# A change to a kernel

A Trainium2 kernel in raw Bass. Each change is traced through the code before it is run; then its result is given, and at the end why.

## The inputs

From the reference program:

~~~python
D_MODEL = 1024
BATCH = 1
SEQ = 256
DEPTH = 1
C_CONV = D_MODEL
K_CONV = 31
HEAD_DIM = 64
N_HEADS = D_MODEL // HEAD_DIM
N_KV_HEADS = N_HEADS // 8
GROUP = N_HEADS // N_KV_HEADS
WINDOW = 128
Q_BLOCK = 128
N_EXPERTS = 32
TOP_K = 4
D_FF = D_MODEL
SWIGLU_LIMIT = 7.0
SWIGLU_ALPHA = 1.702
MOE_BLOCK = 128
EPS = 1e-5
N_GLU = 2 * C_CONV
N_Q = N_HEADS * HEAD_DIM
N_KV = N_KV_HEADS * HEAD_DIM
N_GATE = 2 * D_MODEL
N_IN = N_GLU + N_Q + 2 * N_KV + N_GATE
kernel_name = "hybrid_conformer_swa_sink_alibi_moe"
_drawn_inputs = setup_inputs
def setup_inputs(seed: int = 0) -> dict:
    key = jax.random.key(seed)
    ks = jax.random.split(key, 26)
    f = jnp.float32
    nrm = lambda k, shape, s: jax.random.normal(k, shape, f) * s
    D, F, E = D_MODEL, D_FF, N_EXPERTS
    return {
        "x": nrm(ks[0], (BATCH, SEQ, D), 1.0),
        "g_mix": 1.0 + nrm(ks[1], (D,), 0.05),
        "w_in": nrm(ks[2], (D, N_IN), D ** -0.5),
        "b_in": nrm(ks[3], (N_IN,), 0.02),
        "conv_w": nrm(ks[4], (K_CONV, C_CONV), K_CONV ** -0.5),
        "conv_b": nrm(ks[5], (C_CONV,), 0.02),
        "conv_ln_g": 1.0 + nrm(ks[6], (C_CONV,), 0.05),
        "conv_ln_b": nrm(ks[7], (C_CONV,), 0.02),
        "w_conv_out": nrm(ks[8], (C_CONV, D), C_CONV ** -0.5),
        "b_conv_out": nrm(ks[9], (D,), 0.02),
        "attn_sinks": nrm(ks[10], (N_HEADS,), 0.5),
        "w_attn_out": nrm(ks[11], (N_Q, D), N_Q ** -0.5),
        "b_attn_out": nrm(ks[12], (D,), 0.02),
        "w_out": nrm(ks[13], (D, D), D ** -0.5),
        "g_ffn": 1.0 + nrm(ks[14], (D,), 0.05),
        "w_router": nrm(ks[15], (D, E), D ** -0.5),
        "b_router": nrm(ks[16], (E,), 0.01),
        "w_gate": nrm(ks[17], (E, D, F), D ** -0.5),
        "b_gate": nrm(ks[18], (E, F), 0.02),
        "w_up": nrm(ks[19], (E, D, F), D ** -0.5),
        "b_up": nrm(ks[20], (E, F), 0.02),
        "w_down": nrm(ks[21], (E, F, D), F ** -0.5),
        "b_down": nrm(ks[22], (E, D), 0.02),
        "g_final": 1.0 + nrm(ks[23], (D,), 0.05),
    }
def setup_inputs(seed=0):
    import zlib
    import numpy as np
    out = dict(_drawn_inputs(seed))
    spreads = {}
    factors = {'conv_ln_b': 3.074, 'b_gate': 6.501, 'b_up': 8.0, 'b_down': 6.139}
    for name, (base, spread) in spreads.items():
        noise = np.random.default_rng([zlib.crc32(name.encode()), seed]).standard_normal(out[name].shape)
        drawn = base * np.exp(spread * noise) if base else spread * noise
        out[name] = __import__('jax').numpy.asarray(drawn.astype(out[name].dtype))
    for name, factor in factors.items():
        out[name] = (out[name] * factor).astype(out[name].dtype)
    return out
~~~

## The kernel

This version passes the check below. Parts that the changes do not touch are left out, as marked.

~~~python
import concourse.bass as bass
from concourse import mybir
from contextlib import ExitStack
P = 128
D = 1024
T = 256
TT = T // P
C = D // P
KTAPS = 31
HD = 64
NH = 16
GROUP = 8
NE = 32
TOPK = 4
CAP = 64
# ... lines 16 to 24 left out
SLOTS = 12
PIECE = 2048
COLS = PIECE // C
KPP = PIECE // D
N_GLU, N_Q, N_KV = 2 * D, D, 2 * 2 * HD
GLU_COLS = [off + COLS * i for i in range(D // COLS) for off in (0, D)]
IN_COLS = GLU_COLS + [N_GLU + COLS * i for i in range((N_Q + N_KV + 2 * D) // COLS)]
# ... lines 32 to 34 left out
KV_PIECE = N_GLUP + N_QP
GATE0 = KV_PIECE + 1
NO = D // COLS
NW = D // (P * KPP)
CONV0 = NZ
ATTN0 = NZ + NO
# ... lines 41 to 49 stand in the diff
                  ("conv_ln_b", D), ("b_conv_out", D), ("b_attn_out", D), ("g_ffn", D)):
    VEC[_name] = (_row, _n // P)
    _row += _n // P
VROWS = _row
def build(nc, t_in, out):
# ... lines 55 to 57 left out
    X = mybir.AxisListType.X
    ctx = ExitStack()
    with ctx:
        def sb(name, shape, dt=f32):
            return ctx.enter_context(nc.sbuf_tensor(name, shape, dt))
        def sem(name):
            return ctx.enter_context(nc.semaphore(name))
        ring = sb("ring", [P, SLOTS, PIECE])
        x = sb("x_tok", [P, TT, D])
        xh = sb("x_normed", [P, TT, D])
        hT = sb("hT", [P, C, T])
        u = sb("u_padded", [P, C, KTAPS - 1 + T])
        cv = sb("conv_out", [P, C, T])
        gates = sb("gates", [P, 2 * C, T])
        qT = sb("qT", [P, C, T])
        kpad = sb("kT_zero_padded", [P, 4, T])
# ... lines 74 to 79 left out
        cw = attn[:, P:P + C * KTAPS].rearrange("p (c k) -> p c k", c=C)
        spare = sb("spare_piece", [P, PIECE])
        sigb = sb("glu_sigmoid", [P, 2, 2, T])
        vecs = sb("vectors", [P, VROWS])
# ... lines 84 to 89 stand in the diff
        ndist = sb("minus_distance", [P, 2 * P])
        iota = sb("slot_iota", [P, 2, CAP])
        sinks = sb("sinks", [P, NH])
# ... lines 93 to 99 stand in the diff
        sneg = sb("softmax_minus_max", [P, 2, 2, 4])
        ssum = sb("softmax_sum", [P, 2, 2, 4])
        ssnk = sb("softmax_sink", [P, 2, 2, 4])
# ... lines 103 to 113 left out
        def over(t, off, *dims):
            flat = t[:].rearrange("p a b -> p (a b)") if len(t.shape) == 3 else t[:]
            n = 1
            for d in dims:
                n *= d
            ap = flat[:, off:off + n]
            if len(dims) == 2:
                ap = ap.rearrange("p (a b) -> p a b", a=dims[0])
            if len(dims) == 3:
                ap = ap.rearrange("p (a b c) -> p a b c", a=dims[0], b=dims[1])
            return ap
        cen = cv
        sq = over(u, 0, C, T)
        glu_work = sigb[:].rearrange("p a b c -> p (a b c)")
        ln_means, ln_stds, ln_rstds, ln_sums = (glu_work[:, k * T:(k + 1) * T] for k in range(4))
        oT = qT
        hfT = cv
        rt = over(kpad, 0, 6 * TT, NE).rearrange("p (k t) e -> p k t e", k=6)
        wT = vT[0:NE, :]
# ... lines 133 to 149 stand in the diff
        pos, blockno, eids, zero96, enum = (over(kpad, 96, 96), over(kpad, 192, EXTRA), over(kpad, 208, EXTRA),
                                            over(kpad, 224, 96), over(kpad, 320, NE))
        bank = [ctx.enter_context(nc.psum_tensor(f"bank{i}", [P, 512], f32)) for i in range(8)]
        Y = [[bank[2 * t + h] for h in range(2)] for t in range(TT)]
        A, B, G, DN = bank[4], bank[5], bank[6], bank[7]
        ROUTER_BANKS = ((0, 1), (2, 7))
        x_loaded, vecs_loaded, small_loaded, k_swapped = sem("x_loaded"), sem("vecs_loaded"), sem("small_loaded"), sem("k_swapped")
        bgu_loaded, bdown_loaded, gfin_loaded, out_stored = sem("bgu_loaded"), sem("bdown_loaded"), sem("gfin_loaded"), sem("out_stored")
        moe_full = [sem(f"moe_full{i}") for i in range(MSLOTS)]
        further_full = [sem(f"further_full{i}") for i in range(MPE)]
        slot_full = [sem(f"slot_full{i}") for i in range(SLOTS)]
        piece_done = sem("piece_done")
        consts = sem("consts")
        u_zero, u_ready = sem("u_zero"), sem("u_ready")
        squares, squares_dve, stds = sem("squares"), sem("squares_dve"), sem("stds")
        z_out, gates_on = sem("z_out"), sem("gates_on")
        ln_sq, ln_std, ln_sig = sem("ln_sq"), sem("ln_std"), sem("ln_sig")
        exps, pt_out, ot_out = sem("exps"), sem("pt_out"), sem("ot_out")
        vecsT, cwT, xTp = sem("vecsT"), sem("cwT"), sem("xTp")
        vtr, s_done, pt_done, pv_done, ln_mean, ln_var = (sem("vtr"), sem("s_done"), sem("pt_done"), sem("pv_done"),
                                                          sem("ln_mean"), sem("ln_var"))
        hfT_done, logit_done, rank_done = sem("hfT_done"), sem("logit_done"), sem("rank_done")
        dve = sem("dve_step")
        vecs_out, cw_out, xh_ready, hT_ready, v_out = sem("vecs_out"), sem("cw_out"), sem("xh_ready"), sem("hT_ready"), sem("v_out")
        taps = sem("taps")
# ... lines 175 to 180 stand in the diff
        le_exp, rstd_ready = sem("le_exp"), sem("rstd_ready")
        n_ready, ov_ready, ov_step = sem("n_ready"), sem("ov_ready"), sem("ov_step")
        sel_ready, gathered, xg_out, xT_done, xT_ready = sem("sel_ready"), sem("gathered"), sem("xg_out"), sem("xT_done"), sem("xT_ready")
# ... lines 184 to 190 stand in the diff
            return ring[:, n % SLOTS, :].rearrange("p (c n) -> p c n", c=C)
        def by_rows(n):
            return ring[:, n % SLOTS, :].rearrange("p (k n) -> p k n", k=KPP)
        def arrived(eng, n, later=0):
            eng.wait_ge(slot_full[n % SLOTS], 16 * (n // SLOTS + 1) + 16 * later)
# ... lines 196 to 210 left out
        def _(sp):
# ... lines 212 to 232 left out
            def load(m, e, j):
                sp.dma_start(moe_slot(m), piece_of(e, j)).then_inc(moe_full[m % MSLOTS], 16)
            def first_piece(m, free, value):
                sp.wait_ge(free, value)
                load(m, m // MPE, m % MPE)
# ... lines 238 to 241 left out
            first_piece(SLOTS + 3, pt_done, 12)
            first_piece(SLOTS + 4, pv_done, 4)
            for m in range(1, 8):
                first_piece(m, piece_done, FRONT + m - SLOTS + 1)
# ... lines 246 to 251 stand in the diff
                        continue
                    sp.wait_ge(piece_done, b * MPE + (FRONT + j - MSLOTS + 1))
                    load(r * MPE + j, b, j)
            blocks(sp, expert_pieces)
            sp.wait_ge(n_ready, 1)
            n_blocks = sp.value_load(nblk_i[0:1, 0:1], min_val=NE, max_val=NBLK)
            with sp.If(NE < n_blocks):
                sp.wait_ge(ov_ready, 1)
                sp.wait_ge(piece_done, FRONT + NE * MPE)
                with sp.Fori(NE, NBLK) as b:
                    with sp.If(b < n_blocks):
                        e = sp.value_load(eid_i[0:1, bass.ds(b - NE, 1)], min_val=0, max_val=NE - 1)
                        for j in range(MPE):
# ... lines 265 to 273 stand in the diff
            def step(ins):
                own[0] += 1
                ins.then_inc(consts, 1)
                pool.wait_ge(consts, own[0])
# ... lines 278 to 283 left out
            pool.memset(kpad[:], 0.0).then_inc(k_zeroed, 1)
            pool.dma_start(sinks[:], t_in["attn_sinks"].partition_broadcast(P)).then_inc(small_loaded, 16)
            pool.dma_start(brt[:], t_in["b_router"].partition_broadcast(P)).then_inc(small_loaded, 16)
            pool.dma_start(wrt[:], t_in["w_router"].rearrange("(c p) e -> p c e", p=P)).then_inc(small_loaded, 16)
# ... lines 288 to 310 left out
            for i in range(N_GLUP // 2):
                pool.wait_ge(z_out, 2 * i + 2)
                pool.tensor_tensor(u[:, 2 * i:2 * i + 2, KTAPS - 1:], u[:, 2 * i:2 * i + 2, KTAPS - 1:],
                                   sigb[:, i % 2], ALU.mult).then_inc(u_ready, 1)
# ... lines 315 to 320 stand in the diff
                act.dma_start(vrows[row:row + n, :], t_in[name].rearrange("(c p) -> c p", p=P)).then_inc(vecs_loaded, 16)
            act.dma_start(cwrows, t_in["conv_w"]).then_inc(vecs_loaded, 16)
            act.wait_ge(consts, 3)
            act.preload_act_table(ACT.Sqrt)
            act.wait_ge(x_loaded, 16)
            act.activation(xh[:, 0, :], x[:, 0, :], ACT.Square, accum_out=ss[:, 0, 0:1]).then_inc(squares, 1)
            act.wait_ge(squares, 1)
            act.wait_ge(squares_dve, 1)
            act.activation(std[:, 0, :], ss[:, 0, :], ACT.Sqrt, scale=1.0 / D, bias=eps[:, 0:1]).then_inc(stds, 1)
            act.wait_ge(vecs_out, 1)
            def evacuate(n, dst, func=ACT.Identity):
                act.wait_ge(piece_done, n + 1)
                for j in range(2):
                    last = act.activation(dst[j], bank[n % 3][:, j * T:(j + 1) * T], func,
                                          bias=vec("b_in", IN_COLS[n] // P + j))
                return last.then_inc(z_out, 1)
            for i in range(N_GLUP // 2):
# ... lines 338 to 340 left out
                act.wait_ge(piece_done, 2 * i + 2)
                for j in range(2):
                    last = act.activation(sigb[:, i % 2, j, :], bank[(2 * i + 1) % 3][:, j * T:(j + 1) * T], ACT.Sigmoid,
                                          bias=vec("b_in", IN_COLS[2 * i + 1] // P + j))
# ... lines 345 to 349 left out
            for g in range(2):
                rows = slice(g * HD, (g + 1) * HD)
                act.activation(kpad[rows, 3 * g, :], bank[KV_PIECE % 3][rows, 0:T], ACT.Identity,
                               bias=vec("b_in", IN_COLS[KV_PIECE] // P, rows))
            act.activation(vT[:], bank[KV_PIECE % 3][:, T:2 * T], ACT.Identity,
                           bias=vec("b_in", IN_COLS[KV_PIECE] // P + 1)).then_inc(z_out, 1)
# ... lines 356 to 358 left out
            def gate_piece(i):
                evacuate(GATE0 + i, [gates[:, 2 * i + j, :] for j in range(2)])
            def transposed_probs(q):
                if q >= 1:
                    act.wait_ge(pv_done, q)
                for k in range(3):
                    act.wait_ge(pt_done, 3 * q + k + 1)
                    act.activation(pt[:, k, :], bank[6 + k % 2][:], ACT.Copy).then_inc(pt_out, 1)
            def attention_out(q):
                act.wait_ge(pv_done, q + 1)
                for n in range(TT):
                    last = act.activation(oT[:, 2 * q:2 * q + 2, n * P:(n + 1) * P],
                                          bank[6 + n][:, 0:T].rearrange("p (c s) -> p c s", c=2), ACT.Copy)
                last.then_inc(ot_out, 1)
            def exponentials(q):
                act.wait_ge(s_masked, q + 1)
                for j in range(4):
                    for n, (lo, hi) in enumerate(((0, P), (P, 3 * P))):
                        act.activation(sc[:, q % 2, j, lo:hi], sc[:, q % 2, j, lo:hi], ACT.Exp, scale=SCALE,
                                       bias=sneg[:, q % 2, n, j:j + 1], accum_out=ssum[:, q % 2, n, j:j + 1])
                act.activation(ssnk[:, q % 2], ssnk[:, q % 2], ACT.Exp).then_inc(exps, 1)
# ... lines 380 to 407 stand in the diff
            for t in range(TT):
                act.wait_ge(xnew_ready, t + 1)
# ... lines 410 to 422 stand in the diff
            def moe_block(b, then_gather=True):
# ... lines 424 to 429 stand in the diff
                act.wait_ge(swT_done, b + 2)
                act.activation(swT, B[:, 0:T].rearrange("p (t s) -> p t s", t=TT), ACT.Copy).then_inc(swT_out, 1)
                act.wait_ge(piece_done, b * MPE + (FRONT + 3 * NW))
                act.activation(yb, DN[:], ACT.Copy).then_inc(yb_out, 1)
# ... lines 434 to 439 left out
            with act.If(NE < n_blocks):
                copy_xg(NE)
# ... lines 442 to 454 stand in the diff
            def step(ins):
                own[0] += 1
                ins.then_inc(dve, 1)
                dv.wait_ge(dve, own[0])
            dv.wait_ge(x_loaded, 16)
            dv.scalar_tensor_tensor(xh[:, 1, :], x[:, 1, :], 1.0, x[:, 1, :], ALU.mult, ALU.mult,
                                    accum_out=ss[:, 0, 1:2]).then_inc(squares_dve, 1)
# ... lines 462 to 466 left out
            for t in range(TT):
                dv.tensor_scalar(xh[:, t, :], x[:, t, :], rstd[:, 0, t:t + 1], None, ALU.mult).then_inc(xh_ready, 1)
            g0 = VEC["g_mix"][0]
            for i in range(4):
                dv.wait_ge(xTp, i + 1)
# ... lines 472 to 477 stand in the diff
            dv.wait_ge(small_loaded, 48)
            step(dv.tensor_scalar(sinks8[:], sinks[:], 1.0 / SCALE, None, ALU.mult))
            dv.wait_ge(cw_out, 1)
            with dv.Fori(0, C // 2) as i:
                dv.wait_ge(u_ready, i + 1)
                for k in range(KTAPS):
                    for j in range(2):
                        src = u[:, bass.ds(2 * i + j, 1), k:k + T].rearrange("p a t -> p (a t)")
                        dst = cv[:, bass.ds(2 * i + j, 1), :].rearrange("p a t -> p (a t)")
# ... lines 487 to 493 left out
            dv.wait_ge(taps, C * KTAPS)
            def mask_and_max(q):
                heads = slice(4 * q, 4 * q + 4)
                dv.wait_ge(s_done, q + 1)
                if q == 0:
                    dv.wait_ge(consts, 10)
                if q >= 2:
                    dv.wait_ge(pt_done, 3 * (q - 1))
                for j in range(4):
                    slope = SLOPES[4 * q + j] / SCALE
                    dv.scalar_tensor_tensor(sc[:, q % 2, j, 0:P], ndist[:, P:2 * P], slope,
                                            bank[3][:, j * P:(j + 1) * P], ALU.mult, ALU.add)
                    last = dv.scalar_tensor_tensor(sc[:, q % 2, j, P:3 * P], ndist[:], slope,
                                                   bank[4 + j // 2][:, (j % 2) * T:(j % 2 + 1) * T], ALU.mult, ALU.add)
                step(last)
                dv.reduce_max(smax[:, 0, :], sc[:, q % 2, :, 0:P], axis=X)
                step(dv.reduce_max(smax[:, 1, :], sc[:, q % 2, :, P:3 * P], axis=X))
                snk = sinks8[:, heads].unsqueeze(1).to_broadcast([P, 2, 4])
                step(dv.tensor_tensor(smax[:], smax[:], snk, ALU.max))
                step(dv.tensor_scalar(sneg[:, q % 2], smax[:], -SCALE, None, ALU.mult))
                snk = sinks[:, heads].unsqueeze(1).to_broadcast([P, 2, 4])
                dv.tensor_tensor(ssnk[:, q % 2], sneg[:, q % 2], snk, ALU.add).then_inc(s_masked, 1)
            def divide(q):
                dv.wait_ge(exps, q + 1)
                step(dv.tensor_tensor(ssum[:, q % 2], ssum[:, q % 2], ssnk[:, q % 2], ALU.add))
                step(dv.reciprocal(ssum[:, q % 2], ssum[:, q % 2]))
                for n, (lo, hi) in enumerate(((0, P), (P, 3 * P))):
                    last = dv.tensor_tensor(sc[:, q % 2, :, lo:hi], sc[:, q % 2, :, lo:hi],
                                            ssum[:, q % 2, n, :].unsqueeze(2).to_broadcast([P, 4, hi - lo]), ALU.mult)
                last.then_inc(p_ready, 1)
# ... lines 524 to 536 left out
                def step(ins):
                    own[0] += 1
                    ins.then_inc(ov_step, 1)
                    dv.wait_ge(ov_step, own[0])
# ... lines 541 to 570 left out
                dv.tensor_copy(eid_i[:], eids).then_inc(ov_ready, 1)
            dv.wait_ge(vtr, 1)
# ... lines 573 to 596 stand in the diff
            for i in range(1, NO):
                out_piece(0, i)
            for i in range(NO):
                out_piece(1, i)
                dv.wait_ge(y_out, NO + i + 1)
                dv.tensor_tensor(gates[:, 2 * i:2 * i + 2, :], gates[:, 2 * i:2 * i + 2, :],
# ... lines 603 to 613 stand in the diff
                for i in range(2):
                    dv.wait_ge(hfT_done, 2 * t + i + 1)
                    dv.tensor_tensor(hfT[:, 4 * i:4 * i + 4, t * P:(t + 1) * P],
# ... lines 617 to 632 stand in the diff
            fourth = m8[:, :, TOPK - 1:TOPK].to_broadcast([P, TT, NE])
            dv.tensor_tensor(eq, L, fourth, ALU.is_equal)
            step(dv.tensor_tensor(gt, L, fourth, ALU.is_gt))
# ... lines 636 to 646 left out
            dv.wait_ge(consts, 18)
# ... lines 648 to 664 left out
            def moe_block(b, then_gather=True):
# ... lines 666 to 679 left out
                dv.scalar_tensor_tensor(hidden, uclip, 1.0, gmin, ALU.add, ALU.mult).then_inc(act_ready, 1)
# ... lines 681 to 688 left out
            dv.tensor_scalar(nblk_i[:], nblk_f[:, 0:1], float(NE), None, ALU.add).then_inc(n_ready, 1)
            tokensT(0)
            dv.wait_ge(swT_done, 1)
            dv.tensor_copy(wT, bank[5][0:NE, 0:T]).then_inc(wT_out, 1)
# ... lines 693 to 696 left out
            with dv.If(NE < n_blocks):
                further_blocks()
                select(NE)
                tokensT(NE)
# ... lines 701 to 718 stand in the diff
            pe.wait_ge(vecs_loaded, 16 * (len(VEC) + 1))
            pe.transpose(bank[6][:, 0:VROWS], vrows, ident[0:VROWS, 0:VROWS]).then_inc(vecsT, 1)
            for c in range(C):
# ... lines 722 to 724 left out
            def transpose_x(banks, done):
                for i in range(4):
# ... lines 727 to 731 left out
                    last.then_inc(done, 1)
            pe.wait_ge(xh_ready, TT)
            transpose_x((0, 1, 2, 3), xTp)
            pe.wait_ge(hT_ready, 4)
            def project(n, src):
                arrived(pe, n)
                if n >= 3:
                    m = n - 3
                    if m < NZ:
                        pe.wait_ge(z_out, m + 1)
                    else:
                        pe.wait_ge(y_out, m - NZ + 1)
                w = by_cols(n)
                for j in range(2):
                    for c in range(C):
                        last = pe.matmul(bank[n % 3][:, j * T:(j + 1) * T], w[:, c, j * P:(j + 1) * P], src[:, c, :],
                                         start=(c == 0), stop=(c == C - 1))
                last.then_inc(piece_done, 1)
            def scores(q):
                if q == 0:
# ... lines 752 to 759 stand in the diff
                                         kpad[:, q // 2 * 2:q // 2 * 2 + 2, keys], start=True, stop=True)
                last.then_inc(s_done, 1)
            def turn_probs(q):
                pe.wait_ge(p_ready, q + 1)
                if q >= 1:
                    pe.wait_ge(ot_out, q)
                for k in range(3):
                    if k == 2:
                        pe.wait_ge(pt_out, 3 * q + 1)
                    for j in range(4):
                        last = pe.transpose(bank[6 + k % 2][:, j * P:(j + 1) * P],
                                            sc[:, q % 2, j, k * P:(k + 1) * P], ident[:])
                    last.then_inc(pt_done, 1)
            def attend(q):
                pe.wait_ge(pt_out, 3 * q + 3)
                kv = slice(q // 2 * HD, (q // 2 + 1) * HD)
                for dst, keys, k, start, stop in ((6, 0, 0, True, True), (7, 0, 1, True, False), (7, 1, 2, False, True)):
                    for par in range(2):
                        probs = pt[:, k, :].rearrange("p (c two s) -> p c two s", c=2, two=2)[:, :, par, :]
# ... lines 779 to 786 stand in the diff
            pe.wait_ge(vecs_out, 1)
            for t in range(TT):
# ... lines 789 to 819 stand in the diff
            project(CONV0 + 3, cen)
            pe.wait_ge(ot_out, 4)
            for i in range(NO):
                project(ATTN0 + i, oT)
# ... lines 824 to 834 stand in the diff
                for i in range(2):
                    for j in range(4):
                        c = 4 * i + j
                        last = pe.transpose(bank[ROUTER_BANKS[t][i]][:, j * P:(j + 1) * P],
                                            x[:, t, c * P:(c + 1) * P], ident[:])
                    last.then_inc(hfT_done, 1)
# ... lines 841 to 849 stand in the diff
            for i in range(NW):
                last = residual(1, i)
                last.then_inc(piece_done, 1)
                if i == 1:
# ... lines 854 to 867 stand in the diff
                    for h in range(2):
                        last = pe.matmul(G[h * CAP:(h + 1) * CAP, :], sel[:, t, :], xh[:, t, h * 512:(h + 1) * 512],
# ... lines 870 to 876 left out
            def scatter(ends=False):
                for t in range(TT):
                    for h in range(2):
                        rows = slice(h * CAP, (h + 1) * CAP)
                        last = pe.matmul(Y[t][h][:], swT[rows, t, :], yb[rows, :], start=False, stop=ends)
# ... lines 882 to 906 stand in the diff
                    pe.wait_ge(moe_full[m % MSLOTS], cycle * (16 * CYCLE * MPE // MSLOTS) + 16 * (m // MSLOTS + 1))
                    return moe_slot(m)
# ... lines 909 to 914 left out
            def moe_block(b, piece):
                first = isinstance(b, int) and b == 0
                then_gather = not (isinstance(b, int) and b == NE - 1)
                pe.wait_ge(xT_ready, b + 1)
                product(A, 0, piece, lambda c: xT[:, c % 4, c // 4, :], bgate)
                if first:
# ... lines 921 to 934 stand in the diff
                last.then_inc(actT_done, 1)
                if then_gather:
# ... lines 937 to 944 left out
            pe.wait_ge(xh_ready, 2 * TT)
# ... lines 946 to 980 left out
~~~

## The check

Each version is built for the chip and then run in the instruction-level simulator with its race detector on. The run must end, and the outputs must be finite and agree with the reference within bounds. A version can fail by a data race, a semaphore race, a deadlock, NaN or inf, wrong values, a read of memory that it has not written, or a refusal by the build. The simulator fills memory that was never written with NaN and refuses most reads of bytes that still belong to an earlier tile.

## Change 1, to the kernel above

~~~diff
--- before.py
+++ after.py
@@ -41,9 +41,9 @@
 WOUT0 = NZ + 2 * NO
 FRONT = WOUT0 + NW
 MPE = 3 * NW
-MORE = 6
+MORE = 8
 MSLOTS = SLOTS + MORE
-CYCLE = 3
+CYCLE = 5
 VEC = {}
 _row = 0
 for _name, _n in (("g_mix", D), ("b_in", N_GLU + N_Q + N_KV + 2 * D), ("conv_b", D), ("conv_ln_g", D),
@@ -84,6 +84,7 @@
         rows_d = sb("conv_w_rows_then_biases", [2 * NE, D])
         cwrows = rows_d[0:KTAPS, :]
         ident = sb("ident", [P, P])
+        ident4 = sb("four_idents", [P, NE])
         ones = sb("ones", [P, P])
         ones_h = sb("ones_bf16", [P, P], bf16)
         before = sb("strictly_before", [P, P], bf16)
@@ -93,7 +94,7 @@
         brt = sb("b_router", [P, NE])
         wrt = sb("w_router", [P, C, NE])
         eps = sb("eps", [P, 1])
-        ss = sb("sums_of_squares", [P, 3, TT])
+        ss = sb("sums_of_squares", [P, 4, TT])
         std = sb("stds", [P, 2, TT])
         rstd = sb("rstds", [P, 2, TT])
         smax = sb("softmax_max", [P, 2, 4])
@@ -133,17 +134,21 @@
         logits, member, cnt, flag = (over(kpad, 384, TT, NE), over(kpad, 448, TT, NE), over(kpad, 512, NE),
                                      over(kpad, 544, PASSES - 1, NE))
         more = [spare[:], over(hT, 0, PIECE), over(u, 0, PIECE), attn[:, 0:PIECE], attn[:, PIECE:2 * PIECE],
-                over(qT, 0, PIECE)]
-        gmin, sig, uclip, hidden = (over(gates, 512 * k, 512) for k in range(4))
-        actT, xg, xT, yb = over(gates, 2048, 4, 2, CAP), over(gates, 2560, 512), over(gates, 3072, 4, 2, CAP), over(gates, 3584, 512)
-        bdown = over(cv, 0, D)
+                over(qT, 0, PIECE), over(gates, 0, PIECE), x[:].rearrange("p t d -> p (t d)")]
+        xT, actT = over(gates, PIECE, 4, 2, CAP), over(gates, PIECE + 512, 4, 2, CAP)
+        yb, xg = over(gates, PIECE + 1024, 512), over(gates, PIECE + 1536, 512)
+        sig = xg
+        gmin, hidden = over(cv, 0, 512), over(cv, 512, 512)
+        uclip = hidden
         sel = over(cv, 1024, TT, CAP)
         selw = over(cv, 1152, TT, 2 * CAP)
         swT = over(cv, 1408, TT, P)
         bsel = over(cv, 1664, CAP)
+        bdown = glu_work
         bgate, bup = rows_d[0:NE, :], rows_d[NE:2 * NE, :]
         gfin = glu_work
         ysum = xh
+        logit_parts = over(kpad, 640, TT, P)
         tab = over(gates, 0, EXTRA, (PASSES - 1) * NE)
         tab2 = over(gates, 1536, EXTRA, (PASSES - 1) * NE)
         rel = over(kpad, 0, PASSES - 1, NE)
@@ -175,6 +180,8 @@
         s_masked, p_ready = sem("s_masked"), sem("p_ready")
         ln_cen, ln_z, silu_ready, sums_ready = sem("ln_cen"), sem("ln_z"), sem("silu_ready"), sem("sums_ready")
         residual_done, k_zeroed = sem("residual_done"), sem("k_zeroed")
+        mean_out, ident4_ready, parts_done, parts_out = sem("mean_out"), sem("ident4_ready"), sem("parts_done"), sem("parts_out")
+        logits_out, x_added, bdown_used = sem("logits_out"), sem("x_added"), sem("bdown_used")
         y_out, mixed_ready, xnew_ready = sem("y_out"), sem("mixed_ready"), sem("xnew_ready")
         hfT_ready, le_ready, member_ready, rtr_ready, wT_out = (sem("hfT_ready"), sem("le_ready"), sem("member_ready"),
                                                                 sem("rtr_ready"), sem("wT_out"))
@@ -184,7 +191,7 @@
         selw_ready, swT_done, swT_out = sem("selw_ready"), sem("swT_done"), sem("swT_out")
         gmin_ready, sig_ready, act_steps, act_ready = sem("gmin_ready"), sem("sig_ready"), sem("act_steps"), sem("act_ready")
         actT_done, actT_out, yb_out = sem("actT_done"), sem("actT_out"), sem("yb_out")
-        y_done, ysum_ready = sem("y_done"), sem("ysum_ready")
+        y_done, gain_on, ysum_ready, ysum_ready2 = sem("y_done"), sem("gain_on"), sem("ysum_ready"), sem("ysum_ready2")
         def vec(name, c, rows=slice(0, P)):
             return vecs[rows, VEC[name][0] + c:VEC[name][0] + c + 1]
         def by_cols(n):
@@ -246,6 +253,9 @@
             first_piece(SLOTS + 5, piece_done, ATTN0 + NO)
             for m in range(8, SLOTS):
                 first_piece(m, piece_done, FRONT + m - SLOTS + 1)
+            first_piece(SLOTS + 6, piece_done, FRONT)
+            sp.wait_ge(xh_ready, 2 * TT)
+            first_piece(SLOTS + 7, x_added, 1)
             def expert_pieces(b, r, cycle):
                 for j in range(MPE):
                     if isinstance(b, int) and b * MPE + j < MSLOTS:
@@ -265,9 +275,11 @@
                             sp.wait_ge(piece_done, b * MPE + (FRONT + j - MPE + 1))
                             sp.dma_start(moe_slot(j), piece_of(e, j)).then_inc(further_full[j], 16)
             for t in range(TT):
-                sp.wait_ge(ysum_ready, t + 1)
-                sp.dma_start(out[0, t * P:(t + 1) * P, :], ysum[:, t, :]).then_inc(out_stored, 16)
-            sp.wait_ge(out_stored, 16 * TT)
+                for h, half_ready in enumerate((ysum_ready, ysum_ready2)):
+                    sp.wait_ge(half_ready, t + 1)
+                    sp.dma_start(out[0, t * P:(t + 1) * P, h * 512:(h + 1) * 512],
+                                 ysum[:, t, h * 512:(h + 1) * 512]).then_inc(out_stored, 16)
+            sp.wait_ge(out_stored, 16 * 2 * TT)
         @block.gpsimd
         def _(pool):
             own = [0]
@@ -315,6 +327,10 @@
             pool.wait_ge(cwT, 1)
             pool.dma_start(bgate, t_in["b_gate"]).then_inc(bgu_loaded, 16)
             pool.dma_start(bup, t_in["b_up"]).then_inc(bgu_loaded, 16)
+            pool.wait_ge(silu_ready, 1)
+            pool.dma_start(bdown[0:NE, :], t_in["b_down"]).then_inc(bdown_loaded, 16)
+            pool.wait_ge(bdown_used, 1)
+            pool.dma_start(gfin, t_in["g_final"].partition_broadcast(P)).then_inc(gfin_loaded, 16)
         @block.scalar
         def _(act):
             for name, (row, n) in VEC.items():
@@ -380,28 +396,28 @@
             for i in range(4):
                 gate_piece(i)
             exponentials(0)
+            gate_piece(4)
+            transposed_probs(0)
             act.wait_ge(ln_cen, 1)
             act.wait_ge(u_ready, N_GLUP // 2)
             act.activation(sq, cen[:], ACT.Square).then_inc(ln_sq, 1)
-            gate_piece(4)
             exponentials(1)
             gate_piece(5)
-            act.wait_ge(ln_var, 1)
-            act.activation(ln_stds, bank[7][:, 0:T], ACT.Sqrt, scale=1.0 / D, bias=eps[:, 0:1]).then_inc(ln_std, 1)
-            transposed_probs(0)
-            act.wait_ge(ln_z, 1)
-            act.activation(sq, cen[:], ACT.Sigmoid).then_inc(ln_sig, 1)
-            gate_piece(6)
             attention_out(0)
             transposed_probs(1)
             exponentials(2)
+            gate_piece(6)
+            act.wait_ge(ln_var, 1)
+            act.activation(ln_stds, bank[3][:, 0:T], ACT.Sqrt, scale=1.0 / D, bias=eps[:, 0:1]).then_inc(ln_std, 1)
+            attention_out(1)
+            transposed_probs(2)
+            act.wait_ge(ln_z, 1)
+            act.activation(sq, cen[:], ACT.Sigmoid).then_inc(ln_sig, 1)
             gate_piece(7)
-            attention_out(1)
+            attention_out(2)
             act.wait_ge(z_out, NZ)
             act.activation(gates[:], gates[:], ACT.Sigmoid).then_inc(gates_on, 1)
-            transposed_probs(2)
             exponentials(3)
-            attention_out(2)
             transposed_probs(3)
             attention_out(3)
             act.preload_act_table(ACT.Sqrt)
@@ -410,13 +426,12 @@
                 act.activation(xh[:, t, :], x[:, t, :], ACT.Square, accum_out=ss[:, 1, t:t + 1]).then_inc(squares, 1)
             act.wait_ge(squares, 1 + TT)
             act.activation(std[:, 1, :], ss[:, 1, :], ACT.Sqrt, scale=1.0 / D, bias=eps[:, 0:1]).then_inc(stds, 1)
+            act.preload_act_table(ACT.Exp)
             act.wait_ge(rstd_ready, 1)
-            act.activation(xh[:, 0, :], x[:, 0, :], ACT.Copy, scale=rstd[:, 1, 0:1]).then_inc(xh_ready, 1)
-            act.preload_act_table(ACT.Exp)
+            for t in range(TT):
+                act.activation(xh[:, t, :], x[:, t, :], ACT.Copy, scale=rstd[:, 1, t:t + 1]).then_inc(xh_ready, 1)
             act.wait_ge(le_ready, 1)
             act.activation(rt[:, 4], rt[:, 4], ACT.Exp).then_inc(le_exp, 1)
-            act.dma_start(bdown[0:NE, :], t_in["b_down"]).then_inc(bdown_loaded, 16)
-            act.dma_start(gfin, t_in["g_final"].partition_broadcast(P)).then_inc(gfin_loaded, 16)
             def copy_xg(k):
                 act.wait_ge(gathered, k + 1)
                 act.activation(xg, G[:], ACT.Copy).then_inc(xg_out, 1)
@@ -424,6 +439,7 @@
                 act.wait_ge(gmin_ready, b + 1)
                 act.activation(sig, gmin, ACT.Sigmoid, scale=ALPHA).then_inc(sig_ready, 1)
                 if then_gather:
+                    act.wait_ge(act_steps, 2 * b + 1)
                     copy_xg(b + 1)
                 act.wait_ge(actT_done, b + 1)
                 act.activation(actT, A[:].rearrange("p (k h s) -> p k h s", k=4, h=2), ACT.Copy).then_inc(actT_out, 1)
@@ -442,13 +458,21 @@
                 with act.Fori(NE, NBLK) as b:
                     with act.If(b < n_blocks):
                         moe_block(b)
+            def half_scaled(t):
+                act.wait_ge(rstd_ready, 2 + t)
+                act.wait_ge(gain_on, 2 * t + 2)
+                act.activation(ysum[:, t, 512:], ysum[:, t, 512:], ACT.Copy, scale=rstd[:, 0, t:t + 1]).then_inc(ysum_ready2, 1)
             act.preload_act_table(ACT.Sqrt)
             for t in range(TT):
-                act.wait_ge(xnew_ready, TT + t + 1)
-                act.activation(xh[:, t, :], x[:, t, :], ACT.Square, accum_out=ss[:, 2, t:t + 1]).then_inc(squares, 1)
-                act.wait_ge(squares, 2 + TT + t)
+                act.wait_ge(y_done, t + 1)
+                for h in range(2):
+                    act.activation((gmin, hidden)[h], Y[t][h][:], ACT.Square, accum_out=ss[:, 2 + h, t:t + 1]).then_inc(squares, 1)
+                if t == TT - 1:
+                    half_scaled(t - 1)
+                act.wait_ge(squares_dve, 2 + t)
                 act.activation(std[:, 0, t:t + 1], ss[:, 2, t:t + 1], ACT.Sqrt, scale=1.0 / D,
                                bias=eps[:, 0:1]).then_inc(stds, 1)
+            half_scaled(TT - 1)
         @block.vector
         def _(dv):
             own = [0]
@@ -472,6 +496,8 @@
                 dv.tensor_tensor(hT[:, 2 * i:2 * i + 2, :], bank[i][:].rearrange("p (c t) -> p c t", c=2),
                                  vecs[:, g0 + 2 * i:g0 + 2 * i + 2].unsqueeze(2).to_broadcast([P, 2, T]),
                                  ALU.mult).then_inc(hT_ready, 1)
+            dv.wait_ge(consts, 2)
+            dv.reduce_sum(ident4[:], ident[:].rearrange("p (g e) -> p e g", e=NE), axis=X).then_inc(ident4_ready, 1)
             cb = VEC["conv_b"][0]
             dv.wait_ge(cwT, 1)
             dv.tensor_copy(cw, bank[7][:, 0:C * KTAPS].rearrange("p (c k) -> p c k", c=C)).then_inc(cw_out, 1)
@@ -573,24 +599,25 @@
             dv.tensor_copy(v[:], bank[6][:, 0:T].rearrange("p (t c) -> p t c", t=TT)).then_inc(v_out, 1)
             mask_and_max(0)
             dv.reduce_sum(ln_sums, cv[:].rearrange("p c t -> p t c"), axis=X).then_inc(sums_ready, 1)
+            divide(0)
             dv.wait_ge(ln_mean, 1)
-            step(dv.tensor_scalar(ln_means, bank[7][:, 0:T], 1.0 / D, None, ALU.mult))
+            dv.tensor_scalar(ln_means, bank[3][:, 0:T], 1.0 / D, None, ALU.mult).then_inc(mean_out, 1)
+            dv.wait_ge(mean_out, 1)
             dv.tensor_tensor(cen[:], cv[:], ln_means.unsqueeze(1).to_broadcast([P, C, T]), ALU.subtract).then_inc(ln_cen, 1)
             mask_and_max(1)
-            divide(0)
             dv.wait_ge(ln_sq, 1)
             dv.reduce_sum(ln_sums, sq.rearrange("p c t -> p t c"), axis=X).then_inc(sums_ready, 1)
+            divide(1)
+            mask_and_max(2)
+            divide(2)
             dv.wait_ge(ln_std, 1)
             step(dv.reciprocal(ln_rstds, ln_stds))
             step(dv.tensor_tensor(cen[:], cen[:], ln_rstds.unsqueeze(1).to_broadcast([P, C, T]), ALU.mult))
             for c in range(C):
                 last = dv.tensor_scalar(cen[:, c, :], cen[:, c, :], vec("conv_ln_g", c), vec("conv_ln_b", c), ALU.mult, ALU.add)
             last.then_inc(ln_z, 1)
-            divide(1)
             dv.wait_ge(ln_sig, 1)
             dv.tensor_tensor(cen[:], cen[:], sq, ALU.mult).then_inc(silu_ready, 1)
-            mask_and_max(2)
-            divide(2)
             mask_and_max(3)
             out_piece(0, 0)
             divide(3)
@@ -603,11 +630,11 @@
                                  gates[:, C + 2 * i:C + 2 * i + 2, :], ALU.add).then_inc(mixed_ready, 1)
             g1 = VEC["g_ffn"][0]
             for t in range(TT):
-                if t == 0:
-                    dv.wait_ge(residual_done, 1)
-                else:
-                    dv.wait_ge(piece_done, FRONT)
                 for h in range(2):
+                    if t == 0 or h == 0:
+                        dv.wait_ge(residual_done, t + 1)
+                    else:
+                        dv.wait_ge(piece_done, FRONT)
                     last = dv.tensor_tensor(x[:, t, h * 512:(h + 1) * 512], x[:, t, h * 512:(h + 1) * 512],
                                             bank[3 + 2 * t + h][:], ALU.add)
                 last.then_inc(xnew_ready, 1)
@@ -617,16 +644,18 @@
                                      bank[ROUTER_BANKS[t][i]][:].rearrange("p (c s) -> p c s", c=4),
                                      vecs[:, g1 + 4 * i:g1 + 4 * i + 4].unsqueeze(2).to_broadcast([P, 4, P]),
                                      ALU.mult).then_inc(hfT_ready, 1)
+                dv.wait_ge(parts_done, t + 1)
+                dv.tensor_copy(logit_parts[:, t, :], bank[3][:, t * P:(t + 1) * P]).then_inc(parts_out, 1)
             dv.wait_ge(stds, 2)
             dv.reciprocal(rstd[:, 1, :], std[:, 1, :]).then_inc(rstd_ready, 1)
             dv.wait_ge(rstd_ready, 1)
-            dv.tensor_scalar(xh[:, 1, :], x[:, 1, :], rstd[:, 1, 1:2], None, ALU.mult).then_inc(xh_ready, 1)
             L, gt, eq, cum, le, tmp = logits, rt[:, 0], rt[:, 1], rt[:, 2], rt[:, 4], rt[:, 5]
             dv.wait_ge(logit_done, TT)
             for t in range(TT):
-                last = dv.scalar_tensor_tensor(L[:, t, :], bank[3][:, t * NE:(t + 1) * NE], rstd[:, 1, t:t + 1], brt[:],
-                                               ALU.mult, ALU.add)
-            step(last)
+                last = dv.scalar_tensor_tensor(L[:, t, :], bank[3][:, T + t * NE:T + (t + 1) * NE], rstd[:, 1, t:t + 1],
+                                               brt[:], ALU.mult, ALU.add)
+            last.then_inc(logits_out, 1)
+            dv.wait_ge(logits_out, 1)
             dv.max(m8[:, 0, :], L[:, 0, :])
             step(dv.max(m8[:, 1, :], L[:, 1, :]))
             dv.tensor_tensor(le, L, m8[:, :, 0:1].to_broadcast([P, TT, NE]), ALU.subtract).then_inc(le_ready, 1)
@@ -701,18 +730,19 @@
                 with dv.Fori(NE, NBLK) as b:
                     with dv.If(b < n_blocks):
                         moe_block(b)
+            dv.wait_ge(gfin_loaded, 16)
             for t in range(TT):
                 dv.wait_ge(y_done, t + 1)
                 for h in range(2):
-                    last = dv.tensor_tensor(x[:, t, h * 512:(h + 1) * 512], x[:, t, h * 512:(h + 1) * 512], Y[t][h][:], ALU.add)
-                last.then_inc(xnew_ready, 1)
-            dv.wait_ge(gfin_loaded, 16)
-            dv.wait_ge(xnew_ready, 2 * TT)
-            for t in range(TT):
+                    cols = slice(h * 512, (h + 1) * 512)
+                    dv.tensor_tensor(ysum[:, t, cols], Y[t][h][:], gfin[:, cols], ALU.mult).then_inc(gain_on, 1)
+                dv.wait_ge(squares, 3 + TT + 2 * t)
+                dv.tensor_tensor(ss[:, 2, t:t + 1], ss[:, 2, t:t + 1], ss[:, 3, t:t + 1], ALU.add).then_inc(squares_dve, 1)
                 dv.wait_ge(stds, 3 + t)
                 dv.reciprocal(rstd[:, 0, t:t + 1], std[:, 0, t:t + 1]).then_inc(rstd_ready, 1)
                 dv.wait_ge(rstd_ready, 2 + t)
-                dv.scalar_tensor_tensor(ysum[:, t, :], x[:, t, :], rstd[:, 0, t:t + 1], gfin, ALU.mult, ALU.mult).then_inc(ysum_ready, 1)
+                dv.wait_ge(gain_on, 2 * t + 1)
+                dv.tensor_scalar(ysum[:, t, 0:512], ysum[:, t, 0:512], rstd[:, 0, t:t + 1], None, ALU.mult).then_inc(ysum_ready, 1)
         @block.tensor
         def _(pe):
             pe.wait_ge(consts, 2)
@@ -752,8 +782,12 @@
                     pe.wait_ge(k_swapped, 32)
                 else:
                     pe.wait_ge(s_masked, q)
-                for n in range(TT):
+                for n in (1, 0):
                     keys = slice(0, (n + 1) * P)
+                    if n == 0 and q == 1:
+                        pe.wait_ge(mean_out, 1)
+                    if n == 0 and q == 3:
+                        pe.wait_ge(ln_std, 1)
                     for j in range(2):
                         dst = bank[3][:, j * T:(j + 1) * T] if n == 0 else bank[4 + j][:]
                         last = pe.matmul(dst, qT[:, 2 * q + j, n * P:(n + 1) * P],
@@ -779,8 +813,10 @@
                         last = pe.matmul(bank[dst][par * HD:(par + 1) * HD, 0:T], v[:, keys, kv], probs,
                                          start=start, stop=stop)
                 last.then_inc(pv_done, 1)
-            def sum_over_partitions(done):
-                pe.matmul(bank[7][:, 0:T], ones[:], ln_sums, start=True, stop=True).then_inc(done, 1)
+            def sum_over_partitions(k, masked, done):
+                pe.wait_ge(sums_ready, k + 1)
+                pe.wait_ge(s_masked, masked)
+                pe.matmul(bank[3][:, 0:T], ones[:], ln_sums, start=True, stop=True).then_inc(done, 1)
             for n in range(GATE0 + 1):
                 project(n, hT)
             pe.wait_ge(z_out, GATE0)
@@ -789,31 +825,27 @@
                 last = pe.transpose(bank[6][:, t * P:(t + 1) * P], vT[:, t * P:(t + 1) * P], ident[:])
             last.then_inc(vtr, 1)
             scores(0)
-            for i in range(1, 4):
+            for i in range(1, 5):
                 project(GATE0 + i, hT)
+            sum_over_partitions(0, 1, ln_mean)
             scores(1)
             pe.wait_ge(cw_out, 1)
-            pe.wait_ge(sums_ready, 1)
-            sum_over_partitions(ln_mean)
-            project(GATE0 + 4, hT)
+            pe.wait_ge(v_out, 1)
+            turn_probs(0)
             project(GATE0 + 5, hT)
-            pe.wait_ge(sums_ready, 2)
-            sum_over_partitions(ln_var)
-            pe.wait_ge(v_out, 1)
-            pe.wait_ge(ln_std, 1)
-            turn_probs(0)
-            project(GATE0 + 6, hT)
             attend(0)
             scores(2)
             turn_probs(1)
-            project(GATE0 + 7, hT)
+            project(GATE0 + 6, hT)
+            sum_over_partitions(1, 3, ln_var)
             attend(1)
             scores(3)
+            turn_probs(2)
+            project(GATE0 + 7, hT)
+            attend(2)
             pe.wait_ge(silu_ready, 1)
             project(CONV0, cen)
-            turn_probs(2)
             project(CONV0 + 1, cen)
-            attend(2)
             turn_probs(3)
             project(CONV0 + 2, cen)
             attend(3)
@@ -824,11 +856,13 @@
             def residual(t, i):
                 arrived(pe, WOUT0 + i)
                 pe.wait_ge(mixed_ready, i + 1)
-                for k in range(KPP):
-                    for h in range(2):
+                for h in range(2):
+                    for k in range(KPP):
                         last = pe.matmul(bank[3 + 2 * t + h][:], gates[:, 2 * i + k, t * P:(t + 1) * P],
                                          by_rows(WOUT0 + i)[:, k, h * 512:(h + 1) * 512],
                                          start=(i == 0 and k == 0), stop=(i == NW - 1 and k == KPP - 1))
+                    if t == 1 and h == 0 and i == NW - 1:
+                        last.then_inc(residual_done, 1)
                 return last
             def turn_new_x(t):
                 pe.wait_ge(xnew_ready, t + 1)
@@ -841,9 +875,17 @@
             def router_logits(t):
                 pe.wait_ge(hfT_ready, 2 * t + 2)
                 for c in range(C):
-                    last = pe.matmul(bank[3][:, t * NE:(t + 1) * NE], hfT[:, c, t * P:(t + 1) * P], wrt[:, c, :],
-                                     start=(c == 0), stop=(c == C - 1))
-                last.then_inc(logit_done, 1)
+                    rows = slice(c % 4 * NE, (c % 4 + 1) * NE)
+                    last = pe.matmul(bank[3][rows, t * P:(t + 1) * P], wrt[:, c, :], hfT[:, c, t * P:(t + 1) * P],
+                                     start=(c < 4), stop=(c >= 4))
+                last.then_inc(parts_done, 1)
+            def sum_of_parts(t):
+                pe.wait_ge(parts_out, t + 1)
+                pe.wait_ge(ident4_ready, 1)
+                pe.matmul(bank[3][:, T + t * NE:T + (t + 1) * NE], logit_parts[:, t, :], ident4[:],
+                          start=True, stop=True).then_inc(logit_done, 1)
+            def add_x(t, h):
+                return pe.matmul(Y[t][h][:], ident[:], x[:, t, h * 512:(h + 1) * 512], start=True, stop=False)
             for i in range(NW):
                 last = residual(0, i)
             last.then_inc(residual_done, 1)
@@ -854,14 +896,20 @@
                     turn_new_x(0)
                 if i == 2:
                     router_logits(0)
+            sum_of_parts(0)
             turn_new_x(1)
             router_logits(1)
+            sum_of_parts(1)
+            for t, h in ((0, 0), (0, 1), (1, 0)):
+                add_x(t, h)
             pe.wait_ge(member_ready, 1)
             pe.matmul(bank[4][:, 0:NE], before[:], member_h[:, 0, :], start=True, stop=True)
             pe.matmul(bank[4][:, NE:2 * NE], ones_h[:], member_h[:, 0, :], start=True, stop=False)
             pe.matmul(bank[4][:, NE:2 * NE], before[:], member_h[:, 1, :], start=False, stop=True)
             pe.matmul(bank[4][:, 2 * NE:3 * NE], ones_h[:], member_h[:, 0, :], start=True, stop=False)
             pe.matmul(bank[4][:, 2 * NE:3 * NE], ones_h[:], member_h[:, 1, :], start=False, stop=True).then_inc(rank_done, 1)
+            pe.wait_ge(logits_out, 1)
+            add_x(1, 1).then_inc(x_added, 1)
             def gather(k):
                 pe.wait_ge(sel_ready, k + 1)
                 for t in range(TT):
@@ -882,25 +930,27 @@
                     if ends:
                         last.then_inc(y_done, 1)
             def product(dst, first, piece, lhs, bias):
-                if bias is not None:
-                    rows = slice(0, NE) if bias is bgate else slice(NE, 2 * NE)
-                    for h in range(2):
-                        pe.matmul(dst[h * CAP:(h + 1) * CAP, :], bsel[rows, :], bias[:, h * 512:(h + 1) * 512],
-                                  start=True, stop=False)
                 for i in range(NW):
                     j = first + i
                     w = piece(j)
                     for k in range(KPP):
                         for h in range(2):
                             last = pe.matmul(dst[h * CAP:(h + 1) * CAP, :], lhs(KPP * i + k), w[:, k, h * 512:(h + 1) * 512],
-                                             start=(bias is None and i == 0 and k == 0), stop=(i == NW - 1 and k == KPP - 1))
+                                             start=(i == 0 and k == 0), stop=(i == NW - 1 and k == KPP - 1))
                     last.then_inc(piece_done, 1)
+                    if i == 0 and bias is not None:
+                        rows = slice(0, NE) if bias is bgate else slice(NE, 2 * NE)
+                        for h in range(2):
+                            pe.matmul(dst[h * CAP:(h + 1) * CAP, :], bsel[rows, :], bias[:, h * 512:(h + 1) * 512],
+                                      start=False, stop=False)
             def start_y():
                 pe.wait_ge(wT_out, 1)
                 pe.wait_ge(bdown_loaded, 16)
                 for t in range(TT):
                     for h in range(2):
-                        pe.matmul(Y[t][h][:], wT[:, t * P:(t + 1) * P], bdown[0:NE, h * 512:(h + 1) * 512], start=True, stop=False)
+                        last = pe.matmul(Y[t][h][:], wT[:, t * P:(t + 1) * P], bdown[0:NE, h * 512:(h + 1) * 512],
+                                         start=False, stop=False)
+                last.then_inc(bdown_used, 1)
             def piece_of_cycle(r, cycle):
                 def piece(j):
                     m = r * MPE + j
@@ -921,14 +971,14 @@
                     pe.wait_ge(wT_out, 1)
                 else:
                     pe.wait_ge(swT_out, b)
+                if not first:
+                    pe.wait_ge(yb_out, b)
+                    scatter()
                 product(B, NW, piece, lambda c: xT[:, c % 4, c // 4, :], bup)
                 if then_gather:
                     gather(b + 1)
                 if first:
                     start_y()
-                else:
-                    pe.wait_ge(yb_out, b)
-                    scatter()
                 pe.wait_ge(act_ready, b + 1)
                 for i in range(4):
                     last = pe.transpose(A[:, i * P:(i + 1) * P], hidden[:, i * P:(i + 1) * P], ident[:])
~~~

### Trace

1. Hunks in order.
- Constants: MORE 6→8, MSLOTS 18→20, CYCLE 3→5.
- Tiles: adds `ident4`; `ss` grows to four rows.
- Aliases: `more` gains gates[0:2048] and x. xT/actT/yb/xg move to gates 2048..4095, `sig = xg`, gmin/hidden move to cv, `uclip = hidden`, bdown moves to glu_work, logit_parts is at kpad 640.
- Semaphores added: mean_out, ident4_ready, parts_*, logits_out, x_added, bdown_used, gain_on, ysum_ready2.
- SP: two more first pieces; the output is stored in halves.
- Pool: takes over the bdown and gfin DMAs.
- ACT: attention/layernorm order, both xh copies, an act_steps wait, a new tail.
- DVE: ident4, layernorm order, residual waits, logit parts, tail.
- PE: scores order, sums in bank 3, split router, add_x, bias after piece 0, earlier scatter.

2. Slot arithmetic. NW=4 and MPE=12. A cycle has 60 pieces, so 60/20=3 fills per slot, and PE's cycle term is 16*60//20=48. Piece m=0 waits for 16, m=20 for 32, m=59 for 48; the next cycle adds 48. SP skips m<20. For b=1, j=8 (m=20, slot 0) it waits for FRONT+12+8-20+1=FRONT+1, the completion of piece 0. At b=31, j=11, m=383 takes slot 3 and waits for FRONT+364, the completion of piece 363. The body of `blocks` is left out.

3. Slot 18 is gates[0:2048]. Its last readers are the residual matmuls, and piece_done FRONT follows them. Slot 19 is x. Its readers are ACT's xh copies (xh_ready 4) and PE's add_x; `add_x(1, 1).then_inc(x_added, 1)` is the last of four in-order matmuls. SP waits for both. The final code no longer reads x. `tab` overlaps slot 18, but block 31 uses slot 18 for j=6, an up piece. The waits in `further_blocks` are left out; tab2 (1536..2975) reached live MoE buffers under the old layout as well.

4. glu_work as bdown: is any layernorm scratch alive? The reads of ln_means, ln_stds and ln_rstds all precede silu_ready, and PE's read of ln_sums precedes ln_var. Pool waits for silu_ready. gfin then overwrites bdown after bdown_used, which is on the last start_y matmul. Both DMAs have their new issuer, so the waits on bdown_loaded and gfin_loaded can be met.

5. Attention, first trip. PE: scores(0), gates 1..4, then the bank 3 sum after sums_ready 1 and s_masked 1. DVE: mask 0, sums, divide(0), then ln_mean. divide(0) needs exps 1, which ACT gives after gates 0..3, all projected by then. scores(1) with n=0 waits for mean_out, so bank 3 is not overwritten before DVE reads it. turn_probs(0) follows cw_out and v_out; banks 7 and 6 are free.

6. Middle trip. ACT: transposed_probs(0), square, exp(1), gate 5, attention_out(0). PE has projected gate 5 and run attend(0). scores(2) needs s_masked 2, which comes after cen. turn_probs(1) needs p_ready 2 and ot_out 1; neither depends on it. The second sum waits for s_masked 3; mask 2 needs only s_done 3 and pt_done 3. scores(3) with n=0 waits for ln_std. Before it ACT needs transposed_probs(1), exp(2) and gate 6, all supplied.

7. Last trip. ln_z follows divide(2), ACT writes ln_sig, and gate 7 is projected after turn_probs(2). attend(2) feeds attention_out(2). mask 3 follows silu; divide(3) follows out_piece(0,0), whose CONV0 precedes turn_probs(3) on PE. There is no cycle.

8. Residual: residual_done reaches 1 after t=0 and 2 at t=1, h=0, i=3, k=1. DVE reads bank 5 then, while PE writes bank 6. For h=1 it waits for FRONT. The counts match.

9. Router: `bank[3][rows, t*P:...]` gets one 32-partition quadrant per c%4. c<4 starts and c+4 adds. The Trainium skill's PSUM page makes the cleared region a bank times the written quadrants, so the four groups do not disturb each other. ident4[p,e] is 1 where p%32=e, so the second matmul sums the quadrants and restores token rows. DVE copies t=0 before parts_out 1, and PE's next bank 3 write waits for it. logit_parts covers 640..895 of 1024, clear of flag (544..639). ident4 is written after consts 2 and signalled to PE.

10. Y accumulation: add_x starts banks 0, 1, 2 after hfT_ready 4, and bank 3 after logits_out. start_y then uses start=False on set bits, and the identity product puts x into Y. No later start=True touches banks 0..3 in the printed lines. The moved scatter waits for swT_out b and yb_out b before PE can signal anything that permits their replacement.

11. Bias now follows piece 0 with start=False, so the sum is complete by piece 3. But `last.then_inc(piece_done, 1)` now precedes the bsel read. Could DVE's tokensT(b+1) overwrite bsel on that count? Its waits are left out. A wait for piece NW+1 would be too early; a wait for all of B would be safe. This remains open.

12. `sig = xg`: ACT writes sig, then copy_xg(b+1) waits for act_steps 2b+1. That guards the product that reads sig if it is the first of two increments per block; those lines are left out. Reuse of xg by the next sig follows product A, hence the transposes. `uclip = hidden` makes the last multiply in place on the same addresses; the next uclip follows PE's transposes through product B.

13. Tail counts. squares stands at 3; the two halves make 5, then 7, and DVE waits for 5 and 7. squares_dve goes 1, 2, 3; stds 3, 4; rstd_ready 2, 3; gain_on is awaited at 1 and 3 by DVE, 2 and 4 by ACT. half_scaled(0) needs only t=0 work, so there is no cycle. Four stores give 64=16*2*TT.

14. Tail access. ACT executes `act.activation((gmin, hidden)[h], Y[t][h][:], ACT.Square, ...)` and DVE `dv.tensor_tensor(ysum[:, t, cols], Y[t][h][:], gfin[:, cols], ALU.mult)`. Both wait only for y_done t+1, so both may read bank 2t+h together. Their data cannot differ by order, since neither writes. The Trainium skill's PSUM page, however, counts read against read on one bank and quadrant as a collision on the chip. No semaphore separates the two. Whether the race detector counts a pair of reads is not shown.

15. Weighing. Every printed count, alias and wait cycle closes. Three places stay open: the paired Y reads (an unordered bank conflict on the chip, harmless as a data race), bsel's overwrite, and the order of act_steps. The first is the riskiest and would show as B. The riskiest new access that does close is the DMA into x, held by `first_piece(SLOTS + 7, x_added, 1)` after xh_ready 4. The forecast leans narrowly to a pass, on the view that two reads conflict in no data.

Verdict before the run: it passes the check (chance of passing: 60 in 100).

### Result

The version failed with a data race.

~~~text
PsumBankConflict: PSUM bank conflict (core 0): Activation READ(bank0) and the earlier DVE READ(bank0) both use PSUM bank 0, partitions 0-31, and nothing orders them: the earlier instruction is DVE instruction #723 and engine Activation is only synchronized with DVE instructions through #722.
Prior Instruction I-2673 : DVE TensorTensor wait:S[y_done]>=1 out=[dt.float32@x_normed_set:[[2048, 128], [1, 512]]] in=[dt.float32@bank0_set:[[512, 128], [1, 512]], dt.float32@glu_sigmoid_set:[[1024, 128], [1, 512]]] op=AluOpType.mult  update:S[gain_on]++1
Current Instruction I-1091 : ACT Activation wait:S[y_done]>=1 out=[dt.float32@conv_out_set:[[2048, 128], [1, 512]], dt.float32@sums_of_squares_set+4:[[8, 128], [1, 1]]] in=[dt.float32@bank0_set:[[512, 128], [1, 512]], 0, 1, 0] func=ActivationFunctionType.Square  update:S[squares]++1
~~~

## Trying a fix

Step 14 found this fault: ACT's `ACT.Square` and DVE's multiply into `ysum` both read bank 0 after `y_done` alone, unordered at DVE #723. A repair must order every `Y[t][h]` pair; DVE waiting for the existing `squares` count does so without a new semaphore.

~~~diff
--- before.py
+++ after.py
@@ -736,6 +736,6 @@
                 for h in range(2):
                     cols = slice(h * 512, (h + 1) * 512)
+                    dv.wait_ge(squares, 2 + TT + 2 * t + h)
                     dv.tensor_tensor(ysum[:, t, cols], Y[t][h][:], gfin[:, cols], ALU.mult).then_inc(gain_on, 1)
-                dv.wait_ge(squares, 3 + TT + 2 * t)
                 dv.tensor_tensor(ss[:, 2, t:t + 1], ss[:, 2, t:t + 1], ss[:, 3, t:t + 1], ALU.add).then_inc(squares_dve, 1)
                 dv.wait_ge(stds, 3 + t)
~~~

`squares` stands at 3, so the four DVE reads wait for 4, 5, 6 and 7, each the completion of ACT's read of the same bank. The removed wait equals the h=1 wait. ACT's squares for a t need nothing from DVE's same t beyond what t-1 supplied, so no cycle appears. The remaining risk is a tail or value fault that the conflict hid; MoE work before the tail has already run. Chance of passing: 88 in 100.

The patched version passed the check.

The run confirms that waiting for `squares` before each DVE read of `Y[t][h]` removes the conflict on all four banks; the patched version was not run on a chip. It cures the fault. DVE no longer starts at `y_done` beside ACT; of ACT's reads of `Y`, DVE's h=0 read can overlap only the h=1 read of the same t, which is in another bank. ACT waiting for `gain_on` 2t+h+1 would be another place. Dropping the old wait loses no order, since h=1 waits for the same count.

## Why change 1 failed

The deciding rule is in the Trainium skill's PSUM page: two engines on one bank and quadrant need an order, reads against reads included.

Before the change only DVE read the final `Y` banks. ACT squared `x` from SBUF after `xnew_ready`.

On a chip the kernel would be at fault where the two reads fall together: the page reports wrong data for most colliding reads, and a run that ends in error.

The trace in hindsight. Step 14 quoted the right pair, the right semaphore and the right page, but said "Their data cannot differ by order, since neither writes." That is false for PSUM: the same page says that colliding readers mostly get wrong data. Step 15 repeated it as "harmless as a data race" and let an assumption about the detector decide for a pass. The check as printed fails a version by a data race but does not say whether a pair of reads counts; the page does count such a pair as a collision, so the forecast should have leaned to a failure. The identical `y_done` waits, with no wait on `gain_on` or `squares` between the two reads, were enough to forecast a bank conflict.

The counts in steps 2, 8 and 13 recount correctly. The places left open in steps 11 and 12, `bsel` and `act_steps`, are untouched by the repair; the patched version keeps those lines and passed, so the check reported nothing on them there.

To carry over. When a change lets two of TensorE, ScalarE and VectorE access one PSUM bank, look for an order between the two accesses in each quadrant that they share, whatever columns they touch. Two reads conflict there as a read and a write do.
